# A change to a kernel

A Trainium2 kernel in raw Bass. Each change is traced through the code before it is run; then its result is given, and at the end why.

## The inputs

From the reference program:

~~~python
D_MODEL = 1024
BATCH = 1
SEQ = 512
DEPTH = 1
ATTN_HEAD_DIM = 64
ATTN_WIDTH = D_MODEL // 2
ATTN_HEADS = ATTN_WIDTH // ATTN_HEAD_DIM
GLA_HEADS = 4
GLA_VAL_WIDTH = D_MODEL // 2
GLA_KEY_WIDTH = GLA_VAL_WIDTH // 2
GLA_DK = GLA_KEY_WIDTH // GLA_HEADS
GLA_DV = GLA_VAL_WIDTH // GLA_HEADS
GLA_GATE_RANK = 16
GLA_TAU = 16.0
GLA_CHUNK = 64
MIX_WIDTH = ATTN_WIDTH + GLA_VAL_WIDTH
IN_SPLITS = (ATTN_WIDTH, ATTN_WIDTH, ATTN_WIDTH,
             GLA_KEY_WIDTH, GLA_KEY_WIDTH, GLA_VAL_WIDTH, GLA_VAL_WIDTH, 2 * GLA_GATE_RANK)
IN_WIDTH = sum(IN_SPLITS)
DILATED_BRANCHES = ((128, 1), (512, 4), (2048, 16))
HALF_SPAN = 64
T5_BUCKETS = 32
T5_MAX_DISTANCE = 1024
NEG_INF = -1e30
N_EXPERTS = 32
TOP_K = 4
D_FF = D_MODEL
SWIGLU_LIMIT = 7.0
SWIGLU_ALPHA = 1.702
MOE_BLOCK = 128
NORM_EPS = 1e-5
kernel_name = "hybrid_dilated_attn_gla_moe_encoder"
_drawn_inputs = setup_inputs
def setup_inputs(seed: int = 0) -> dict:
    key = jax.random.key(seed)
    ks = jax.random.split(key, 20)
    f32 = jnp.float32
    nrm = lambda k, shape, s: jax.random.normal(k, shape, f32) * s
    return {
        "x": nrm(ks[0], (BATCH, SEQ, D_MODEL), 1.0),
        "norm1_g": 1.0 + nrm(ks[1], (DEPTH, D_MODEL), 0.02),
        "w_in": nrm(ks[2], (DEPTH, D_MODEL, IN_WIDTH), D_MODEL ** -0.5),
        "rel_bias": nrm(ks[3], (T5_BUCKETS, ATTN_HEADS), 0.5),
        "gla_wg_fwd": nrm(ks[4], (DEPTH, GLA_GATE_RANK, GLA_KEY_WIDTH), GLA_GATE_RANK ** -0.5),
        "gla_bg_fwd": nrm(ks[5], (DEPTH, GLA_KEY_WIDTH), 0.1),
        "gla_wg_bwd": nrm(ks[6], (DEPTH, GLA_GATE_RANK, GLA_KEY_WIDTH), GLA_GATE_RANK ** -0.5),
        "gla_bg_bwd": nrm(ks[7], (DEPTH, GLA_KEY_WIDTH), 0.1),
        "gla_norm_g": 1.0 + nrm(ks[8], (DEPTH, GLA_VAL_WIDTH), 0.02),
        "w_out": nrm(ks[9], (DEPTH, MIX_WIDTH, D_MODEL), MIX_WIDTH ** -0.5),
        "norm2_g": 1.0 + nrm(ks[10], (DEPTH, D_MODEL), 0.02),
        "router_w": nrm(ks[11], (DEPTH, D_MODEL, N_EXPERTS), D_MODEL ** -0.5),
        "router_b": nrm(ks[12], (DEPTH, N_EXPERTS), 0.01),
        "moe_w1": nrm(ks[13], (DEPTH, N_EXPERTS, D_MODEL, 2 * D_FF), D_MODEL ** -0.5),
        "moe_b1": nrm(ks[14], (DEPTH, N_EXPERTS, 2 * D_FF), 0.01),
        "moe_w2": nrm(ks[15], (DEPTH, N_EXPERTS, D_FF, D_MODEL), D_FF ** -0.5),
        "moe_b2": nrm(ks[16], (DEPTH, N_EXPERTS, D_MODEL), 0.01),
        "final_g": 1.0 + nrm(ks[17], (D_MODEL,), 0.02),
    }
def setup_inputs(seed=0):
    import zlib
    import numpy as np
    out = dict(_drawn_inputs(seed))
    spreads = {}
    factors = {'moe_b1': 8.0, 'moe_b2': 8.0, 'final_g': 2.874}
    for name, (base, spread) in spreads.items():
        noise = np.random.default_rng([zlib.crc32(name.encode()), seed]).standard_normal(out[name].shape)
        drawn = base * np.exp(spread * noise) if base else spread * noise
        out[name] = __import__('jax').numpy.asarray(drawn.astype(out[name].dtype))
    for name, factor in factors.items():
        out[name] = (out[name] * factor).astype(out[name].dtype)
    return out
~~~

## The kernel

This version passes the check below. Parts that the changes do not touch are left out, as marked.

~~~python
from contextlib import ExitStack
import numpy as np
import concourse.bass as bass
from concourse import mybir
F32 = mybir.dt.float32
I32 = mybir.dt.int32
U32 = mybir.dt.uint32
ALU = mybir.AluOpType
ACT = mybir.ActivationFunctionType
AX = mybir.AxisListType
P = 128
D, SEQ = 1024, 512
NT, NK = SEQ // P, D // P
# ... lines 14 to 22 left out
E, TOPK, FF = 32, 4, 1024
NF = FF // P
LIMIT, ALPHA = 7.0, 1.702
SLOTS = 96
GR = 32
NG = SLOTS // GR
NJ = P // GR
# ... lines 30 to 32 left out
OV_COLS = E * THR
COLS = E + OV_COLS + 1
PAD = 4096
NEG = -1e30
REL = 1024
TW = SEQ + 3 * P
CI, CU, CO, CIO = 0, 128, 256, 384
# ... lines 40 to 46 stand in the diff
    i = np.arange(SLOTS)
    return GR * (i // GR) + 8 * (i % 4) + i % GR // 4
def shape_constants():
    cf, cl = np.zeros((P, NCF), np.float32), np.zeros((P, NG * P), np.float32)
    p = np.arange(P)
    cf[:, CI:CI + P] = np.eye(P)
    cf[:, CU:CU + P] = np.triu(np.ones((P, P)), 1)
    cf[:, CO:CO + P] = 1.0
    cf[:, CIO:CTH] = np.arange(E)
# ... lines 56 to 61 stand in the diff
    s, c = np.arange(P)[:, None], np.arange(P)[None, :]
    same = s // CH == c // CH
# ... lines 64 to 66 left out
    rel = (SEQ - 1) - np.arange(REL)
# ... lines 68 to 124 left out
def encoder_block(nc, x, norm1_g, norm2_g, bg_f, bg_b, gla_g, w_in, rel_bias, wg_f, wg_b, w_out, router_w, router_b,
                  w1, b1, w2, b2, final_g, const_f, const_late, const_i, const_rel, out):
    ctx = ExitStack()
    def sem(name):
        return ctx.enter_context(nc.semaphore(name))
    SIZE = 53208
    RING = 40960
    mem = ctx.enter_context(nc.sbuf_tensor("mem", [P, SIZE], F32))
    def view(at, *shape, parts=P, dt=F32):
        n = int(np.prod(shape))
        assert at + n <= SIZE
        a = mem[0:parts, at:at + n]
        if dt is not F32:
            a = a.bitcast(dt)
        if len(shape) == 2:
            a = a.rearrange("p (a b) -> p a b", a=shape[0])
        if len(shape) == 3:
            a = a.rearrange("p (a b c) -> p a b c", a=shape[0], b=shape[1])
        if len(shape) == 4:
            a = a.rearrange("p (a b c d) -> p a b c d", a=shape[0], b=shape[1], c=shape[2])
        return a
    W1 = [view(16384 * q, NK, 2 * FF) for q in range(2)]
    W2 = view(32768, NF, D)
# ... lines 148 to 164 left out
    ST = view(o_ga, 4, NCH, DV)
# ... lines 166 to 171 left out
    at = o_qd
    def take(n):
        nonlocal at
        at += n
        return at - n
# ... lines 177 to 187 left out
    assert at <= o_ks, at
    X = view(RING, NT, D)
    o_l = RING
# ... lines 191 to 197 stand in the diff
    JUNK = view(o_t, D)
    ABS = [view(o_t + 512 * q, 2, 2, P) for q in range(2)]
    HN = [view(o_t + D * q, D) for q in range(2)]
    HT = [view(o_t + 2048 + NK * P * q, NK, P) for q in range(2)]
    XG = view(o_t, NG, D // NJ)
    XT = view(o_t + 768, NG, NK, GR)
    at = o_t + 4096
    OH0 = [view(at + 2 * COLS * (t % NG) + 2 * E + SLOTS * (t // NG), SLOTS) for t in range(NT)]
    SEL = [view(at + 2 * COLS * g + 2 * E + 2 * SLOTS, P) for g in range(NG)]
    TAB = view(at, NG, COLS, 2)
    TABI = view(take(2 * NG * COLS), NG, COLS, 2, dt=I32)
    T96 = view(take(2 * E), 2 * E, parts=SLOTS)
    CMP = view(take(E * THR), E, THR)
    NB, BE = view(take(E), E), view(take(E), E)
    PAIR = view(take(HALF), HALF, parts=GR)
# ... lines 213 to 225 stand in the diff
    AV = view(o_av, NT, 512)
    MSK = view(o_av, 2, 512)
    o_wg, o_zt, o_gz = take(512), take(512), take(256)
    WGt, ZT = view(o_wg, 2, 256), view(o_zt, SEQ)
    win["gz"] = view(o_gz, NK, 32)
# ... lines 231 to 237 stand in the diff
    VT = view(take(NV), NV)
    EG = view(take(32), 4, NCH)
    ssq = view(take(NT * 2), NT, 2)
    st4 = view(take(NT), NT)
    st16 = view(take(16), NT, HG)
    mx4, den4, rden = (view(take(16), 4, NT) for _ in range(3))
    MX = view(take(NT * 8), NT, 8)
    IX = view(take(NT * 8), NT, 8, dt=U32)
    IXF = view(take(NT * TOPK), NT, TOPK)
# ... lines 247 to 257 stand in the diff
    o_pay = take(NT * TOPK * 2)
    PAY, PAYI = view(o_pay, NT, TOPK, 2), view(o_pay, NT, TOPK, 2, dt=I32)
    DST = view(take(NT * TOPK), NT * TOPK, dt=I32)
    OVC = view(take(TOPK * THR), TOPK, THR)
    OV, SA, NO = (view(take(TOPK), TOPK) for _ in range(3))
    EMAP = view(take(64), 64, parts=1, dt=I32)
    CMAP = view(take(64), 64, parts=1, dt=I32)
    PAIRS = view(take(3), 3, parts=1, dt=I32)
    assert at <= o_ci + 2 * P, at
# ... lines 267 to 283 stand in the diff
    emptied, before = [], []
    count, last = {"v": 0, "a": 0}, {}
    for j, (_, e, b) in enumerate(jobs):
# ... lines 287 to 292 left out
    def bank_of(name):
        return bank[jobs[index[name]][2]]
# ... lines 295 to 309 left out
    s_ms = sem("pool_memset")
    ch_v, ch_a = sem("vector_chain"), sem("scalar_chain")
    s_var, s_sq, s_sd = sem("variance_ready"), sem("squares_summed"), sem("root_taken")
# ... lines 313 to 326 left out
    s_tabr, s_acc0 = sem("table_ready"), sem("residual_stored")
    s_emap, s_cmap, s_pay = sem("block_count_ready"), sem("block_maps_ready"), sem("overflow_entries_ready")
    s_tz, s_ov, s_ovl = sem("overflow_table_zero"), sem("overflow_stored"), sem("overflow_loaded")
# ... lines 330 to 335 stand in the diff
    s_oh0, s_g2q = sem("first_onehot_ready"), sem("norm2_quarters_loaded")
    s_b1, s_b1p = sem("b1_loaded"), sem("b1_spread")
    s_hf, s_sig, s_act = sem("hidden_full"), sem("sigmoid_ready"), sem("act_ready")
    s_gi, s_gc, s_si = sem("glu_input_ready"), sem("gates_copied"), sem("rows_ready")
    s_at, s_yf, s_yn = sem("act_t_ready"), sem("y_full"), sem("y_ready")
    s_b2, s_b2p, s_yb = sem("b2_loaded"), sem("b2_spread"), sem("y_with_b2_ready")
    s_yl = [sem(f"sum{t}_loaded") for t in range(NT)]
    s_fin, s_out, s_fg, s_sum = sem("final_ready"), sem("out_stored"), sem("final_g_loaded"), sem("final_root_inverted")
    s_row, s_vl, s_ohl = sem("token_row_loaded"), sem("last_tokens_copied"), sem("last_onehot_ready")
# ... lines 345 to 351 stand in the diff
        return engine.value_load(PAIRS[0:1, n:n + 1], min_val=(2, E // 2 - 1, E // 2 - 3)[n], max_val=E // 2 + HALF)
    block = ctx.enter_context(nc.Block())
    @block.sync
    def _(sp):
# ... lines 356 to 364 left out
        sp.dma_start(CF[:, P:NCF], const_f[:, P:NCF]).then_inc(s_const, 16)
# ... lines 366 to 374 left out
        sp.dma_start(G2, bass.AP(norm2_g.tensor, 0, [[0, P], [1, D]])).then_inc(s_rw, 16)
        sp.dma_start(RB, bass.AP(router_b.tensor, 0, [[0, P], [1, E]])).then_inc(s_rw, 16)
# ... lines 377 to 380 left out
        def static_w2(f, e):
            sp.dma_start(W2[:, 4 * f:4 * f + 4, :],
                         w2[e].rearrange("(p f) n -> p f n", f=NF)[:, 4 * f:4 * f + 4, :]).then_inc(s_w2[f], 16)
# ... lines 384 to 389 left out
        for j in range(NJ):
            sp.dma_start(G2Q[GR * j:GR * (j + 1), :], bass.AP(norm2_g.tensor, j * (D // NJ), [[0, GR], [1, D // NJ]])).then_inc(s_g2q, 16)
        for g in range(NG):
# ... lines 393 to 399 stand in the diff
            quarter = slice(512 * t, 512 * (t + 1))
            sp.dma_start(W1[1][:, NK - 2:NK, quarter],
# ... lines 402 to 404 left out
            sp.wait_ge(s_hn, t + 1)
            sp.dma_start(hn_d[t * P:(t + 1) * P, :], HN[t % 2]).then_inc(s_hst[t], 16)
# ... lines 407 to 412 stand in the diff
        def load_w1(q, k, e):
            sp.dma_start(W1[q][:, 2 * k:2 * k + 2, :],
                         w1[bass.ds(e, 1), :, :].rearrange("e (p k) n -> (e p) k n", k=NK)[:, 2 * k:2 * k + 2, :]
                         ).then_inc(s_w1[q][k], 16)
        def load_w2(f, e):
            sp.dma_start(W2[:, 4 * f:4 * f + 4, :],
                         w2[bass.ds(e, 1), :, :].rearrange("e (p f) n -> (e p) f n", f=NF)[:, 4 * f:4 * f + 4, :]
                         ).then_inc(s_w2[f], 16)
        def reload(i, q, place):
            e1 = sp.value_load(EMAP[0:1, bass.ds(2 * i + (q + 1), 1)], min_val=0, max_val=E - 1)
            e2 = sp.value_load(EMAP[0:1, bass.ds(2 * i + (q + 2), 1)], min_val=0, max_val=E - 1)
            for k in range(NK // 2 + 1):
                if k == place:
                    for f in range(2):
                        sp.wait_ge(s_used, 2 * USES * i + (USES * q + NK // 2 + f + 1))
                        load_w2(f, e1)
                if k < NK // 2:
                    if k < place:
                        sp.wait_ge(s_used, 2 * USES * i + (USES * q + k + 1))
                    load_w1(q, k, e2)
        early = loaded(sp, N_EARLY)
        with sp.Fori(0, early) as i:
            for q in range(2):
                reload(i, q, NK // 2)
            sp.wait_ge(s_cmap, 2)
# ... lines 438 to 440 left out
        sp.wait_ge(s_used, 2 * USES * pairs + NK // 2)
        sp.dma_start(ROW, bass.AP(const_rel.tensor, 33 * REL, [[0, P], [1, SEQ]])).then_inc(s_row, 16)
        sp.dma_start(FG, bass.AP(final_g.tensor, 0, [[0, P], [1, D]])).then_inc(s_fg, 16)
        e1 = sp.value_load(EMAP[0:1, bass.ds(2 * pairs + 1, 1)], min_val=0, max_val=E - 1)
# ... lines 445 to 451 stand in the diff
            sp.wait_ge(s_fin, t + 1)
            sp.dma_start(out[t * P:(t + 1) * P, :], XF[:, t, :]).then_inc(s_out, 16)
        sp.wait_ge(s_out, 16 * NT)
    @block.tensor
    def _(pe):
# ... lines 457 to 462 left out
        def full(name, ins):
            assert index[name] == done[0], (name, jobs[done[0]])
            done[0] += 1
            ins.then_inc(bank_full, 1)
# ... lines 467 to 594 left out
        def gla_out(t):
# ... lines 596 to 603 left out
            parts = [(d, half) for d in range(2) for half in range(2)
# ... lines 605 to 731 left out
            full(("x0", r // 2), first_tokens(u, r))
        b = begin(("rep",))
# ... lines 734 to 740 stand in the diff
            for j in range(NJ):
# ... lines 742 to 754 stand in the diff
        def expert(i, q, groups):
            pe.wait_ge(s_xt, 2 * NG * i + (NG * q + NG))
            for k in range(NK - LATE):
# ... lines 758 to 761 left out
                if k % 2:
                    m.then_inc(s_used, 1)
            pe.wait_ge(s_w1[q][NK // 2 - 1], 16 * i + (16 + 16 * (NT - 1) * q))
            for r in range(groups):
                for k in range(NK - LATE, NK):
                    m = hidden(q, r, k)
                    if r == groups - 1 and k % 2 and (groups == NG or k < NK - 1):
                        m.then_inc(s_used, 1)
                if r < NG - 1:
# ... lines 771 to 791 stand in the diff
        with pe.Fori(0, full_pairs) as i:
            expert(i, 0, NG)
            expert(i, 1, NG)
        with pe.Fori(full_pairs, pairs + 1) as i:
# ... lines 796 to 819 stand in the diff
        pool.memset(held, 0.0).then_inc(s_ms, 1)
        pool.memset(EPSt, EPS).then_inc(s_ms, 1)
        pool.memset(DUM, 1.0).then_inc(s_ms, 1)
        pool.memset(RX, 1.0).then_inc(s_ms, 1)
        pool.memset(WGt, 0.0).then_inc(s_ms, 1)
        pool.wait_ge(s_ms, 5)
# ... lines 826 to 829 left out
        pool.memset(MSK, 1.0).then_inc(s_ms, 1)
        pool.wait_ge(s_ms, 6)
        pool.memset(MSK[:, 0, bass.ds(0, NCH, CH)], 0.0).then_inc(s_ms, 1)
        pool.memset(MSK[:, 1, bass.ds(CH - 1, NCH, CH)], 0.0).then_inc(s_ms, 1)
        pool.wait_ge(s_b, 4)
        pool.memset(AB, 0.0).then_inc(s_zero, 1)
        def hold(n):
# ... lines 837 to 843 stand in the diff
        def directions_added(t):
            wait_empty(pool, ("at", t, 0), ("at", t, 1))
            if t >= 2:
                wait_full(pool, ("o", t - 2, 1))
            both = slice(2 * (t % 2), 2 * (t % 2) + 2)
            pool.tensor_tensor(ABS[t % 2].rearrange("p q f c -> p (q f) c"),
                               AB_PARTS[:, both, :, 0, :].rearrange("p q f c -> p (q f) c"),
                               AB_PARTS[:, both, :, 1, :].rearrange("p q f c -> p (q f) c"), ALU.add).then_inc(s_abs, 1)
        for t in range(NT):
            directions_added(t)
# ... lines 854 to 864 stand in the diff
                pool.indirect_dma_start(out=XG[:, r, :], out_offset=None, in_=quarters,
                                        in_offset=bass.IndirectOffsetOnAxis(GI[:, r:r + 1], 0),
                                        bounds_check=last_row, oob_is_err=False).then_inc(s_gath, 16)
        def normed(t):
            for n in range(2):
                half = slice(n * 512, (n + 1) * 512)
                wait_empty(pool, ("wo", t, n))
                pool.tensor_tensor(HN[t % 2][:, half], X[:, t, half], G2[:, half], ALU.mult).then_inc(s_hx, 1)
        def overflow(t):
            pool.wait_ge(s_pay, t + 1)
            hold(NG + 1 + t)
            for a in range(TOPK):
                pool.indirect_dma_start(out=tab_d.ap(), out_offset=bass.IndirectOffsetOnAxis(DST[:, TOPK * t + a:TOPK * t + a + 1], 0),
                                        in_=PAYI[:, t, a, :], in_offset=None, bounds_check=last_entry,
                                        oob_is_err=False).then_inc(s_ov, 16)
# ... lines 880 to 889 left out
        pool.memset(TABI[:, :, COLS - 1, :], 0).then_inc(s_idx, 1)
        pool.wait_ge(s_hst[2], 16)
# ... lines 892 to 930 stand in the diff
            ins.then_inc(bank_empty["a"], 1)
        def plain(name, dst, scale=1.0):
            wait_full(act, name)
            emptied_by(act.activation(dst, bank_of(name)[:, :], ACT.Copy, scale=scale))
        def by_tiles(name, k, scale=1.0):
            wait_full(act, name)
            emptied_by(act.activation(MIX[:, k // 4, :, k % 4, :], bank_of(name)[:, :].rearrange("p (t b) -> p t b", t=NT), ACT.Copy,
                                      scale=scale))
        def mean_root(t, done):
            act.wait_ge(s_sq, done)
            act.activation(st4[:, t:t + 1], st4[:, t:t + 1], ACT.Sqrt, bias=EPSt, scale=1.0 / D).then_inc(s_sd, 1)
# ... lines 942 to 944 left out
        act.dma_start(ident, const_f[:, 0:P]).then_inc(s_ident, 16)
        for src, at_row in ((norm1_g, V1), (norm2_g, V2), (bg_f, VB), (bg_b, VB + 2), (gla_g, VG)):
            act.dma_start(VRW[at_row:at_row + src.shape[0], :], src).then_inc(s_vec, 16)
        act.wait_ge(s_ms, 3)
        act.activation(DUM[:, 0:1], DUM[:, 1:2], ACT.Sqrt)
        for t in range(NT):
            act.wait_ge(s_x[t], 16)
            act.activation(JUNK, X[:, t, :], ACT.Square, accum_out=st4[:, t:t + 1]).then_inc(s_sq, 1)
            mean_root(t, t + 1)
        for t in range(1, NT):
            wait_empty(act, ("vec",))
            wait_full(act, ("nT", t, 1))
            for c in range(4):
                k = 4 + c
                ins = act.activation(NTt[:, k, t * P:(t + 1) * P], bank_of(("nT", t, 1))[:, c * P:(c + 1) * P], ACT.Copy,
                                     scale=VT[:, V1 + k:V1 + k + 1])
# ... lines 961 to 970 left out
        def bias_rows(h):
            act.dma_start(TB[:, h % 4, :], bass.AP(rel_d, h * REL, [[1, P], [1, TW]])).then_inc(s_tb[h % 4], 16)
# ... lines 973 to 1002 left out
        def probs(i, t):
            act.wait_ge(s_neg, NT * i + t + 1)
            for h in (2 * i, 2 * i + 1):
                act.activation(LP[h][:, t, :], LP[h][:, t, :], ACT.Exp, bias=mx4[:, h % 4, t:t + 1],
                               accum_out=den4[:, h % 4, t:t + 1]).then_inc(s_p, 1)
# ... lines 1008 to 1053 left out
        def squares(t, n):
            wait_empty(act, ("wo", t, n))
            act.wait_ge(s_sq, NT + 2 * t + n)
            act.activation(JUNK2, X[:, t, n * 512:(n + 1) * 512], ACT.Square,
                           accum_out=ssq[:, t, n:n + 1]).then_inc(s_sq, 1)
# ... lines 1059 to 1062 left out
        def top_exp(t):
            act.wait_ge(s_exg, t + 1)
            act.activation(GT[:, t, :], GT[:, t, :], ACT.Exp, accum_out=g4[:, t:t + 1]).then_inc(s_exr, 1)
        for t in range(NT):
# ... lines 1067 to 1078 left out
            act.activation(HN[t % 2], HN[t % 2], ACT.Copy, scale=st4[:, t:t + 1]).then_inc(s_hn, 1)
# ... lines 1080 to 1083 left out
        act.wait_ge(s_cmap, 2)
        pairs = loaded(act, N_PAIRS)
        with act.Fori(0, 2 * pairs + 2) as g:
# ... lines 1087 to 1104 stand in the diff
            act.activation(JUNKF, XF[:, t, :], ACT.Square, accum_out=st4[:, t:t + 1]).then_inc(s_sq, 1)
            mean_root(t, NT + 2 * NT + t + 1)
    @block.vector
    def _(v):
        chain = [0]
        def link(ins):
            chain[0] += 1
            ins.then_inc(ch_v, 1)
            v.wait_ge(ch_v, chain[0])
        def emptied_by(ins):
            ins.then_inc(bank_empty["v"], 1)
# ... lines 1116 to 1119 left out
        def normalized(t):
            v.wait_ge(s_sd, t + 1)
            link(v.reciprocal(st4[:, t:t + 1], st4[:, t:t + 1]))
            v.tensor_scalar(XN[:, t, :], X[:, t, :], st4[:, t:t + 1], None, ALU.mult).then_inc(s_xn, 1)
# ... lines 1124 to 1190 left out
        def states(i):
# ... lines 1192 to 1196 left out
            for q, n in enumerate(order):
                add = bank_of(("ds", i, n % 2))[:, (n // 2) * DV:(n // 2 + 1) * DV]
                to = n - 1 if back else n + 1
                if q == 0:
                    ins = v.tensor_copy(ST[:, i, to, :], add)
                else:
                    ins = v.scalar_tensor_tensor(ST[:, i, to, :], ST[:, i, n, :], EG[:, i, n:n + 1], add,
# ... lines 1204 to 1235 left out
        def masked(t):
            for par in range(2):
# ... lines 1238 to 1240 left out
                for fc in range(2):
                    ins = v.copy_predicated(
# ... lines 1243 to 1282 left out
        io = CF[:, CIO:CIO + E]
        after_slots = CF[:, CSN:CSN + SLOTS].unsqueeze(1).to_broadcast([P, TOPK, SLOTS])
# ... lines 1285 to 1291 stand in the diff
                                       X[:, t, n * 512:(n + 1) * 512], ALU.add))
        def variance(t):
            v.wait_ge(s_sq, NT + 2 * t + 2)
            v.tensor_scalar(st4[:, t:t + 1], ssq[:, t, 0:1], ssq[:, t, 1:2], 1.0 / D, ALU.add, ALU.mult).then_inc(s_var, 1)
        def inverse(t):
            v.wait_ge(s_sd, NT + 2 + t)
            v.reciprocal(st4[:, t:t + 1], st4[:, t:t + 1]).then_inc(s_rs, 1)
# ... lines 1299 to 1317 left out
        def slotted(t):
# ... lines 1319 to 1325 left out
            v.tensor_scalar(OH0[t], CF[:, CSN:CSN + SLOTS], RK, st4[:, t:t + 1],
                            ALU.is_equal, ALU.mult).then_inc(s_oh0, 1)
# ... lines 1328 to 1370 left out
        def linked(*some):
            for ins in some:
                ins.then_inc(ch_v, 1)
            chain[0] += len(some)
            v.wait_ge(ch_v, chain[0])
# ... lines 1376 to 1395 left out
        v.tensor_scalar(PAIRS[:, N_EARLY:N_EARLY + 1], FULL[0:1, :], float(rest), PNL[0:1, 0:1],
                        ALU.is_equal, ALU.add).then_inc(s_emap, 1)
        v.tensor_scalar(PAIRS[:, N_PAIRS:N_PAIRS + 1], FULL[0:1, :], float(rest), PNE[0:1, 0:1],
                        ALU.is_equal, ALU.add).then_inc(s_emap, 1)
# ... lines 1400 to 1403 left out
        emptied_by(v.tensor_tensor(XG[:, 0:2, :], bank_of(("x0", 0))[:, :].rearrange("p (r n) -> p r n", r=2),
                                   G2Q.unsqueeze(1).to_broadcast([P, 2, D // NJ]), ALU.mult))
        wait_full(v, ("x0", 1))
        emptied_by(v.tensor_tensor(XG[:, 2, :], bank_of(("x0", 1))[:, 0:D // NJ], G2Q, ALU.mult))
        wait_empty(v, ("x0", 1))
        tokens_turned()
# ... lines 1410 to 1416 stand in the diff
               v.tensor_scalar(SHIFT, FULL, 2.0, float(1 - 2 * rest), ALU.mult, ALU.add),
               v.scalar_tensor_tensor(DIF, NTH, -1.0, FEW, ALU.add, ALU.subtract),
               v.tensor_tensor(OVE, wide(BE[0:GR, :], E), BLK.unsqueeze(2).to_broadcast([GR, 2, E]), ALU.is_le))
# ... lines 1420 to 1444 left out
        linked(v.tensor_tensor(COLS_IN[:, 2:4, 0], REST, OM, ALU.add))
        linked(v.transpose(ROWS_OUT.rearrange("p a b -> p (a b)"), COLS_IN.rearrange("p a b -> p (a b)")))
        lines = ROWS_OUT[0:1, :, :].rearrange("p (m a) b -> p m (a b)", m=2)
        v.tensor_copy(EMAP[:, 4:64], lines[:, 0, 4:64]).then_inc(s_cmap, 1)
        v.tensor_copy(CMAP[:, 4:64], lines[:, 1, 4:64]).then_inc(s_cmap, 1)
        def next_b1():
# ... lines 1451 to 1458 stand in the diff
        before_loop = chain[0]
        with v.Fori(0, 2 * pairs + 2) as g:
            steps = [0]
            def step(ins):
                steps[0] += 1
                ins.then_inc(ch_v, 1)
                v.wait_ge(ch_v, STEPS * g + before_loop + steps[0])
            v.wait_ge(s_b1p, g + 1)
            def clamp(r):
                if r < NG - 1:
                    v.wait_ge(s_hf, 2 * g + r + 1)
                else:
                    v.wait_ge(s_used, USES * g + NK // 2)
# ... lines 1472 to 1478 left out
            def swiglu(r):
# ... lines 1480 to 1482 left out
                v.transpose(ATT[:, r, :, :], ACTV[:, r, :].rearrange("p (i f) -> p f i", f=NF)).then_inc(s_at, 1)
            for r in range(NG):
                clamp(r)
                swiglu(r)
            v.wait_ge(s_b1, 16 * g + 32)
# ... lines 1488 to 1527 stand in the diff
        total(2)
        total(3)
# ... lines 1530 to 1532 left out
def kernel(**inputs):
    import concourse.bacc as bacc
    from concourse.bass_utils import run_bass_kernel_spmd
    cf, cl, ci, oh = shape_constants()
# ... lines 1537 to 1554 left out
~~~

## The check

Each version is built for the chip and then run in the instruction-level simulator with its race detector on. The run must end, and the outputs must be finite and agree with the reference within bounds. A version can fail by a data race, a semaphore race, a deadlock, NaN or inf, wrong values, a read of memory that it has not written, or a refusal by the build. The simulator fills memory that was never written with NaN and refuses most reads of bytes that still belong to an earlier tile.

## Change 1, to the kernel above

~~~diff
--- before.py
+++ after.py
@@ -40,7 +40,8 @@
 CTH = CIO + E
 CTK = CTH + THR
 CJ = CTK + NT
-CSN = CJ + 1
+CJP = CJ + 1
+CSN = CJP + 1
 NCF = CSN + SLOTS
 V1, V2, VB, VG, NV = 0, 8, 16, 20, 24
 def ranks_of_slots():
@@ -56,6 +57,7 @@
     cf[:, CTH:CTK] = SLOTS * np.arange(1, THR + 1)
     cf[:, CTK:CJ] = NJ * (P * np.arange(NT)[None, :] + p[:, None] - PAD)
     cf[:, CJ] = NJ * PAD + p // GR
+    cf[:, CJP] = NJ * PAD + 2 * (p // (2 * GR))
     cf[:, CSN:NCF] = ranks_of_slots() + 1
     for g in range(NG):
         cl[:, g * P:(g + 1) * P] = p[:, None] == GR * g + p[None, :] % GR
@@ -191,7 +193,7 @@
     HB = view(o_l, NG, 2 * FF // NJ)
     SGM = view(o_l + 1536, NG, FF // NJ)
     ACTV = view(o_l + 2304, NG, FF // NJ)
-    YB = view(o_l + 2304, NG, D // NJ)
+    YB, YB3 = view(o_l + 2304, D // 2), view(o_l + 2304 + D // 2, D // NJ)
     ATT = view(o_l + 3072, NG, NF, GR)
     o_t = RING + 4096
     TB = view(o_t, 4, TW)
@@ -213,13 +215,15 @@
     BLK = view(take(2), 2, parts=GR)
     PN, PN2, PNE, PNL, FULL, FULL2, FIRST, SHIFT = (view(take(1), 1, parts=GR) for _ in range(8))
     REST, OF, OM, OU, UNKNOWN, USED = (view(take(2), 2, parts=GR) for _ in range(6))
-    YN = view(o_t + 2048, NG, D // NJ)
-    z = o_t + 2816
+    YN, YN3 = view(o_t + 2048, D // 2), view(o_t + 2048 + D // 2, D // NJ)
+    TABP, TABPI = view(o_t + 2816, COLS, 2), view(o_t + 2816, COLS, 2, dt=I32)
+    B2T, B2T3 = view(o_t + 1536, D // 2), view(o_t + 3202, D // NJ)
+    B2Q = view(o_t + 3584, D // 2)
+    z = o_t + 3202
     MANY, NTH, FEW, DIF, ORD = (view(z + E * n, E - 4, parts=GR) for n in range(5))
     WHO = view(z + 160, 2, E - 4, parts=GR)
     OVE = view(z + 224, 2, E, parts=GR)
-    COLS_IN, ROWS_OUT = view(z + 288, 4, GR, parts=GR), view(z + 416, 4, GR, parts=GR)
-    assert z + 544 <= o_t + 4 * TW
+    assert z + 288 <= o_t + 3584
     assert at <= o_t + 4 * TW + 2048, at
     at = o_t + 4 * TW + 2048
     o_av = o_t + 4 * TW
@@ -231,7 +235,8 @@
     SQT = view(o_zt, SEQ)
     G2Q = view(o_zt, D // NJ)
     B1Q, B1T = view(o_wg, 2 * FF // NJ), view(o_zt, 2 * FF // NJ)
-    B2Q, B2T = view(o_gz, D // NJ), view(o_t + 1536, D // NJ)
+    COLS_IN, ROWS_OUT = view(o_zt + 256, 4, GR, parts=GR), view(o_zt + 384, 4, GR, parts=GR)
+    B2Q3 = view(o_gz, D // NJ)
     CF = view(take(NCF), NCF)
     o_ci = take(2 * P)
     CIt = view(o_ci, 2 * P, dt=I32)
@@ -247,11 +252,11 @@
     GT = view(take(NT * TOPK), NT, TOPK)
     g4 = view(take(NT), NT)
     RA = view(take(NT * TOPK), NT * TOPK)
-    CJI = view(take(1), 1, dt=I32)
+    CJI, CJPI = (view(take(1), 1, dt=I32) for _ in range(2))
     RB = view(take(E), E)
     held = view(take(3 + NG + NT), 3 + NG + NT)
-    GI, SI = (view(take(NG), NG, dt=I32) for _ in range(2))
-    GTC, VL = view(take(NG), NG), view(take(NG), NG)
+    GI, SI = view(take(NG), NG, dt=I32), view(take(2), 2, dt=I32)
+    GTC, VL = view(take(2), 2), view(take(1), 1)
     EPSt, DUM = view(take(1), 1), view(take(4), 4)
     assert at <= SIZE, at
     at = o_ci
@@ -267,17 +272,18 @@
     XF = view(0, NT, D)
     FG = view(4096, D)
     JUNKF = view(5120, D)
-    OHL, ROW = view(6144, NG, SEQ), view(6144 + NG * SEQ, SEQ)
+    OHL, ROW = view(6144, SEQ), view(6144 + SEQ, SEQ)
     ident = CF[:, CI:CI + P]
     ones = CF[:, CO:CO + P]
     above = CF[:, CU:CU + P]
     thr = CF[:, CTH:CTH + THR].unsqueeze(1)
     banks = ctx.enter_context(nc.psum_tensor("banks", [P, 8 * 512], F32))
     bank = [banks[:, 512 * i:512 * (i + 1)] for i in range(8)]
-    WIDE = banks[:, 1024:3072].rearrange("p (j n) -> p j n", j=NJ)[:, :, 0:D // NJ]
+    LAST = [banks[:, 512 * b:512 * b + D] for b in (0, 6, 4, 2)]
     rel_d = nc.dram_tensor("rel_d", [HA, REL], F32)
     hn_d = nc.dram_tensor("hn_d", [SEQ, D], F32)
     sum_d = nc.dram_tensor("sum_d", [SEQ * NJ, D // NJ], F32)
+    halves_d = bass.AP(sum_d, 0, [[D // NJ, SEQ * NJ - 1], [1, D // 2]])
     tab_d = nc.dram_tensor("tab_d", [SLOTS * OV_COLS, 2], I32)
     jobs = pre_jobs()
     index = {name: j for j, (name, _, _) in enumerate(jobs)}
@@ -330,6 +336,7 @@
     s_w1 = [[sem(f"w1_{'ab'[q]}{k}_loaded") for k in range(NK // 2)] for q in range(2)]
     s_w2 = [sem(f"w2_half{f}_loaded") for f in range(2)]
     s_used = sem("weight_slot_used")
+    s_pad = sem("last_column_cleared")
     s_idx, s_gath, s_yst = sem("indices_copied"), sem("tokens_gathered"), sem("y_added")
     s_xt = sem("xt_ready")
     s_sel = sem("spread_loaded")
@@ -345,7 +352,6 @@
     s_add, s_tot = sem("last_block_turned"), sem("total_ready")
     USES = NK // 2 + 2
     LATE = 3
-    LAST = ((2, 3, 4, 5), (6, 7, 0, 1), (6, 7, 0, 1), (2, 3, 4, 5))
     STEPS = 9
     N_FULL, N_PAIRS, N_EARLY = 0, 1, 2
     def loaded(engine, n):
@@ -393,7 +399,7 @@
             sp.dma_start(SEL[g], const_late[:, g * P:(g + 1) * P]).then_inc(s_sel, 16)
         sp.wait_ge(s_tz, 16)
         sp.dma_start(B1Q[::GR, :], b1[0, :].rearrange("(j n) -> j n", j=NJ)).then_inc(s_b1, 16)
-        sp.dma_start(B2Q[::GR, :], b2[0, :].rearrange("(j n) -> j n", j=NJ)).then_inc(s_b2, 16)
+        sp.dma_start(B2Q3[::GR, :], b2[0, :].rearrange("(j n) -> j n", j=NJ)).then_inc(s_b2, 16)
         rows = sum_d.ap().rearrange("(t p j) n -> t p (j n)", p=P, j=NJ)
         for t in range(NT):
             wait_full(sp, ("wo", t, 1))
@@ -407,6 +413,8 @@
             sp.dma_start(rows[t], X[:, t, :]).then_inc(s_acc0, 16)
         static_w2(1, 0)
         wait_full(sp, ("tab",))
+        for h in range(2):
+            sp.dma_start(B2Q[2 * GR * h:2 * GR * (h + 1):GR, :], bass.AP(b2.tensor, h * (D // 2), [[0, 2], [1, D // 2]])).then_inc(s_b2, 16)
         static_w1(1, 2, 1)
         sp.wait_ge(s_emap, 3)
         pairs = loaded(sp, N_PAIRS)
@@ -445,7 +453,7 @@
         for f in range(2):
             sp.wait_ge(s_used, 2 * USES * pairs + (NK // 2 + f + 1))
             load_w2(f, e1)
-        sp.wait_ge(s_yst, 96 * pairs + 48)
+        sp.wait_ge(s_yst, 64 * pairs + 32)
         for t in range(NT):
             sp.dma_start(XF[:, t, :], rows[t]).then_inc(s_yl[t], 16)
         for t in range(NT):
@@ -734,7 +742,10 @@
         wait_empty(pe, ("tab",))
         pe.wait_ge(s_sel, 16 * NG)
         for g in range(NG):
-            m = pe.matmul(b[:, g * 2 * E:(g + 1) * 2 * E], SEL[g][0:SLOTS, :], T96, start=True, stop=True)
+            pe.matmul(b[:, g * 2 * E:(g + 1) * 2 * E], SEL[g][0:SLOTS, :], T96, start=True, stop=True)
+        for h in range(2):
+            m = pe.matmul(b[2 * GR * h:2 * GR * (h + 1), NG * 2 * E:(NG + 1) * 2 * E], ident[0:SLOTS, 0:2 * GR], T96,
+                          start=True, stop=True)
         full(("rep",), m)
         assert done[0] == len(jobs)
         def hidden(q, r, k):
@@ -742,13 +753,18 @@
                 m = pe.matmul(bank[r][GR * j:GR * (j + 1), :], XT[:, r, k, :],
                               W1[q][:, k, 512 * j:512 * (j + 1)], start=k == 0, stop=k == NK - 1)
             return m
-        def product(r, f2):
-            for c in range(2):
+        def pair_product(half):
+            for f in range(4 * half, 4 * half + 4):
+                for c in range(NJ):
+                    h, r = c // 2, c % 2
+                    m = pe.matmul(bank[3][GR * c:GR * (c + 1), :], ATT[:, r, f, :], W2[:, f, 512 * h:512 * (h + 1)],
+                                  start=f == 0, stop=f == NF - 1, skip_group_check=True)
+            return m
+        def third_product(half):
+            for f in range(4 * half, 4 * half + 4):
                 for j in range(NJ):
-                    m = pe.matmul(bank[3 + r][GR * j:GR * (j + 1), 0:256],
-                                  ATT[:, r, 2 * f2 + c, :], W2[:, 2 * f2 + c, 256 * j:256 * (j + 1)],
-                                  start=f2 == 0 and c == 0, stop=f2 == NF // 2 - 1 and c == 1,
-                                  skip_group_check=True)
+                    m = pe.matmul(bank[4][GR * j:GR * (j + 1), 0:256], ATT[:, 2, f, :], W2[:, f, 256 * j:256 * (j + 1)],
+                                  start=f == 0, stop=f == NF - 1, skip_group_check=True)
             return m
         def also():
             return pe.matmul(bank[7][:, 0:4], ident, ident[:, 0:4], start=True, stop=True, skip_group_check=True)
@@ -771,21 +787,20 @@
                     m.then_inc(s_hf, 1)
             if groups < NG:
                 also().then_inc(s_used, 1)
-            for r, f in (((0, 0), (1, 0), (0, 1), (2, 0), (1, 1), (2, 1)) if groups == NG else
-                         ((0, 0), (1, 0), (0, 1), (1, 1))):
-                if f == 0:
-                    pe.wait_ge(s_at, 2 * NG * i + (NG * q + r + 1))
-                if r == 0:
-                    pe.wait_ge(s_w2[f], 32 * i + (16 * q + 16))
-                product(r, 2 * f)
-                m = product(r, 2 * f + 1)
-                if f == 1 and r < NG - 1:
+            pe.wait_ge(s_at, 2 * NG * i + (NG * q + 2))
+            for half in range(2):
+                pe.wait_ge(s_w2[half], 32 * i + (16 * q + 16))
+                m = pair_product(half)
+                if half:
                     m.then_inc(s_yf, 1)
-                elif r == groups - 1:
+                elif groups < NG:
                     m.then_inc(s_used, 1)
-            if groups < NG:
-                also().then_inc(s_used, 1)
-                pe.wait_ge(s_at, 2 * NG * i + (NG * q + NG))
+                if half == 0 or groups < NG:
+                    pe.wait_ge(s_at, 2 * NG * i + (NG * q + NG))
+                if groups == NG:
+                    third_product(half).then_inc(s_used, 1)
+                elif half:
+                    also().then_inc(s_used, 1)
         pe.wait_ge(s_emap, 3)
         full_pairs = loaded(pe, N_FULL)
         pairs = loaded(pe, N_PAIRS)
@@ -796,24 +811,18 @@
             expert(i, 0, NG)
             expert(i, 1, NG - 1)
         pe.wait_ge(s_yl[0], 16)
-        for j in range(NJ):
-            if j:
-                pe.wait_ge(s_yb, 2 * NG * pairs + (NG + j))
-            pe.matmul(bank[LAST[0][j]][:, 0:D // NJ], ident, XF[:, 0, j * (D // NJ):(j + 1) * (D // NJ)],
-                      start=True, stop=False, skip_group_check=True)
-        pe.wait_ge(s_ohl, NG - 1)
+        for h in range(2):
+            half = slice(512 * h, 512 * (h + 1))
+            pe.matmul(LAST[0][:, half], ident, XF[:, 0, half], start=True, stop=False, skip_group_check=True)
+        pe.wait_ge(s_ohl, 1)
+        pe.wait_ge(s_yn, 4 * pairs + 3)
         for t in range(NT):
             if t == 2:
-                pe.wait_ge(s_tot, 1)
-            if t == 3:
-                pe.wait_ge(s_fin, 1)
-            for r in range(NG - 1):
-                if t == 0:
-                    pe.wait_ge(s_yn, 2 * NG * pairs + (NG + r + 1))
-                for j in range(NJ):
-                    m = pe.matmul(bank[LAST[t][j]][:, 0:D // NJ], OHL[GR * j:GR * (j + 1), r, t * P:(t + 1) * P],
-                                  YN[GR * j:GR * (j + 1), r, :], start=t > 0 and r == 0, stop=r == NG - 2,
-                                  skip_group_check=True)
+                pe.wait_ge(s_yb, 4 * pairs + 4)
+            for h in range(2):
+                r = slice(2 * GR * h, 2 * GR * (h + 1))
+                m = pe.matmul(LAST[t][:, 512 * h:512 * (h + 1)], OHL[r, t * P:(t + 1) * P], YN[r, :], start=t > 0, stop=True,
+                              skip_group_check=True)
             m.then_inc(s_add, 1)
     @block.gpsimd
     def _(pool):
@@ -837,7 +846,7 @@
             pool.tensor_tensor(held[:, 2 + n:3 + n], held[:, 0:1], held[:, 1:2], ALU.add)
         wait_full(pool, ("gate", 3))
         pool.memset(B1Q, 0.0).then_inc(s_ms, 1)
-        pool.memset(B2Q, 0.0).then_inc(s_ms, 1)
+        pool.memset(B2Q3, 0.0).then_inc(s_ms, 1)
         pool.wait_ge(s_ms, 10)
         pool.dma_start(tab_d.ap().rearrange("(s c) v -> s (c v)", s=SLOTS), B1Q[0:SLOTS, 0:2 * OV_COLS].bitcast(I32)).then_inc(s_tz, 16)
         pool.wait_ge(s_tz, 16)
@@ -854,11 +863,9 @@
         last_row = pool.to_reg(SEQ * NJ - 1)
         last_entry = pool.to_reg(SLOTS * OV_COLS - 1)
         quarters = hn_d.ap().rearrange("t (j n) -> (t j) n", j=NJ)
-        def rows_of(dst, column):
-            return pool.tensor_tensor(dst, TABI[:, :, column, 0:1].rearrange("p a b c -> p (a b c)"),
-                                      CJI.to_broadcast([P, NG]), ALU.add)
         def gather(column, copied):
-            rows_of(GI, column).then_inc(s_idx, 1)
+            pool.tensor_tensor(GI, TABI[:, :, column, 0:1].rearrange("p a b c -> p (a b c)"),
+                               CJI.to_broadcast([P, NG]), ALU.add).then_inc(s_idx, 1)
             pool.wait_ge(s_idx, copied)
             hold(NG)
             for r in range(NG):
@@ -892,39 +899,52 @@
         pool.wait_ge(s_hst[3], 16)
         pool.wait_ge(s_tabr, 1)
         pool.wait_ge(s_xt, NG)
+        pool.memset(TABPI[:, COLS - 1, :], 0).then_inc(s_pad, 1)
         gather(slice(1, 2), 2)
         overflow(3)
         pool.wait_ge(s_ov, 16 * NT * TOPK)
         for j in range(NJ):
             pool.dma_start(TABI[GR * j:GR * (j + 1), :, E:COLS - 1, :],
                            tab_d.ap().rearrange("(g i c) v -> i g c v", g=NG, i=GR)).then_inc(s_ovl, 16)
-        pool.wait_ge(s_ovl, 16 * NJ)
+        for h in range(2):
+            pool.dma_start(TABPI[2 * GR * h:2 * GR * (h + 1), E:COLS - 1, :],
+                           tab_d.ap().rearrange("(s c) v -> s c v", s=SLOTS)[0:2 * GR]).then_inc(s_ovl, 16)
+        pool.wait_ge(s_ovl, 16 * (NJ + 2))
+        pool.wait_ge(s_pad, 1)
+        pool.wait_ge(s_tabr, 3)
         pool.wait_ge(s_cmap, 2)
         pool.wait_ge(s_acc0, 16 * NT)
         pool.wait_ge(s_emap, 3)
         pairs = loaded(pool, N_PAIRS)
+        def gates(column):
+            pool.tensor_copy(GTC[:, 0:1], TABP[:, bass.ds(column, 1), 1:2].rearrange("p b c -> p (b c)")).then_inc(s_gc, 1)
+            pool.tensor_copy(GTC[:, 1:2], TAB[:, 2, bass.ds(column, 1), 1:2].rearrange("p b c -> p (b c)")).then_inc(s_gc, 1)
         with pool.Fori(0, 2 * pairs + 1) as g:
             column = pool.value_load(CMAP[0:1, bass.ds(g, 1)], min_val=0, max_val=COLS - 1)
-            pool.tensor_copy(GTC, TAB[:, :, bass.ds(column, 1), 1:2].rearrange("p a b c -> p (a b c)")).then_inc(s_gc, 1)
-            rows_of(SI, bass.ds(column, 1)).then_inc(s_si, 1)
+            gates(column)
+            pool.tensor_tensor(SI[:, 0:1], TABPI[:, bass.ds(column, 1), 0:1].rearrange("p b c -> p (b c)"), CJPI, ALU.add).then_inc(s_si, 1)
+            pool.tensor_tensor(SI[:, 1:2], TABI[:, 2, bass.ds(column, 1), 0:1].rearrange("p b c -> p (b c)"), CJI, ALU.add).then_inc(s_si, 1)
             column = pool.value_load(CMAP[0:1, bass.ds(g + 2, 1)], min_val=0, max_val=COLS - 1)
             pool.wait_ge(s_xt, NG * g + 2 * NG)
             gather(bass.ds(column, 1), g + 3)
-            pool.wait_ge(s_si, g + 1)
-            for r in range(NG):
-                pool.wait_ge(s_yn, NG * g + r + 1)
-                hold(r)
-                pool.indirect_dma_start(out=sum_d.ap(), out_offset=bass.IndirectOffsetOnAxis(SI[:, r:r + 1], 0),
-                                        in_=YN[:, r, :], in_offset=None, bounds_check=last_row, oob_is_err=False,
-                                        compute_op=ALU.add).then_inc(s_yst, 16)
-            pool.wait_ge(s_yst, 48 * g + 48)
+            pool.wait_ge(s_si, 2 * g + 2)
+            pool.wait_ge(s_yn, 2 * g + 1)
+            hold(0)
+            pool.indirect_dma_start(out=halves_d, out_offset=bass.IndirectOffsetOnAxis(SI[:, 0:1], 0),
+                                    in_=YN, in_offset=None, bounds_check=last_row, oob_is_err=False,
+                                    compute_op=ALU.add).then_inc(s_yst, 16)
+            pool.wait_ge(s_yn, 2 * g + 2)
+            hold(1)
+            pool.indirect_dma_start(out=sum_d.ap(), out_offset=bass.IndirectOffsetOnAxis(SI[:, 1:2], 0),
+                                    in_=YN3, in_offset=None, bounds_check=last_row, oob_is_err=False,
+                                    compute_op=ALU.add).then_inc(s_yst, 16)
+            pool.wait_ge(s_yst, 32 * g + 32)
         column = pool.value_load(CMAP[0:1, bass.ds(2 * pairs + 1, 1)], min_val=0, max_val=COLS - 1)
-        pool.tensor_copy(GTC, TAB[:, :, bass.ds(column, 1), 1:2].rearrange("p a b c -> p (a b c)")).then_inc(s_gc, 1)
-        pool.tensor_copy(VL, TABI[:, :, bass.ds(column, 1), 0:1].rearrange("p a b c -> p (a b c)")).then_inc(s_vl, 1)
+        gates(column)
+        pool.tensor_copy(VL, TABPI[:, bass.ds(column, 1), 0:1].rearrange("p b c -> p (b c)")).then_inc(s_vl, 1)
         pool.wait_ge(s_row, 16)
         pool.wait_ge(s_vl, 1)
-        for r in range(NG - 1):
-            pool.tensor_scalar(OHL[:, r, :], ROW, VL[:, r:r + 1], None, ALU.is_equal).then_inc(s_ohl, 1)
+        pool.tensor_scalar(OHL, ROW, VL, None, ALU.is_equal).then_inc(s_ohl, 1)
     @block.scalar
     def _(act):
         def emptied_by(ins):
@@ -1087,18 +1107,22 @@
             following = act.value_load(EMAP[0:1, bass.ds(g + 1, 1)], min_val=0, max_val=E - 1)
             act.wait_ge(s_b1p, g + 1)
             act.dma_start(B1Q[::GR, :], b1[bass.ds(following, 1), :].rearrange("e (j n) -> (e j) n", j=NJ)).then_inc(s_b1, 16)
-            act.wait_ge(s_b2p, g + 1)
-            act.dma_start(B2Q[::GR, :], b2[bass.ds(following, 1), :].rearrange("e (j n) -> (e j) n", j=NJ)).then_inc(s_b2, 16)
+            act.wait_ge(s_b2p, 2 * g + 2)
+            act.dma_start(B2Q3[::GR, :], b2[bass.ds(following, 1), :].rearrange("e (j n) -> (e j) n", j=NJ)).then_inc(s_b2, 16)
+            for h in range(2):
+                act.dma_start(B2Q[2 * GR * h:2 * GR * (h + 1):GR, :],
+                              b2[bass.ds(following, 1), 512 * h:512 * (h + 1)].to_broadcast([2, D // 2])).then_inc(s_b2, 16)
             for r in range(NG):
                 act.wait_ge(s_gi, NG * g + r + 1)
                 act.activation(SGM[:, r, :], HB[:, r, 0:512:2], ACT.Sigmoid, scale=ALPHA).then_inc(s_sig, 1)
-            act.wait_ge(s_gc, g + 1)
-            for r in range(NG):
-                act.wait_ge(s_yb, NG * g + r + 1)
-                act.activation(YN[:, r, :], YB[:, r, :], ACT.Copy, scale=GTC[:, r:r + 1]).then_inc(s_yn, 1)
+            act.wait_ge(s_gc, 2 * g + 2)
+            act.wait_ge(s_yb, 2 * g + 1)
+            act.activation(YN, YB, ACT.Copy, scale=GTC[:, 0:1]).then_inc(s_yn, 1)
+            act.wait_ge(s_yb, 2 * g + 2)
+            act.activation(YN3, YB3, ACT.Copy, scale=GTC[:, 1:2]).then_inc(s_yn, 1)
         act.activation(DUM[:, 2:3], DUM[:, 1:2], ACT.Sqrt)
         act.wait_ge(s_add, 1)
-        act.activation(JUNKF.rearrange("p (j n) -> p j n", j=NJ), WIDE, ACT.Square, accum_out=st4[:, 0:1]).then_inc(s_sq, 1)
+        act.activation(JUNKF, LAST[0], ACT.Square, accum_out=st4[:, 0:1]).then_inc(s_sq, 1)
         mean_root(0, NT + 2 * NT + 1)
         for t in range(1, NT):
             act.wait_ge(s_tot, t)
@@ -1285,7 +1309,8 @@
         v.tensor_copy(EMAP[:, 0:4], CF[0:1, CIO:CIO + 4]).then_inc(ch_v, 1)
         v.tensor_copy(CMAP[:, 0:4], CF[0:1, CIO:CIO + 4]).then_inc(ch_v, 1)
         v.tensor_copy(CJI, CF[:, CJ:CJ + 1]).then_inc(ch_v, 1)
-        chain[0] += 3
+        v.tensor_copy(CJPI, CF[:, CJP:CJP + 1]).then_inc(ch_v, 1)
+        chain[0] += 4
         def added(t, n):
             wait_full(v, ("wo", t, n))
             emptied_by(v.tensor_tensor(X[:, t, n * 512:(n + 1) * 512], bank_of(("wo", t, n))[:, :],
@@ -1410,7 +1435,10 @@
         wait_full(v, ("rep",))
         rows = bank_of(("rep",))[:, 0:NG * 2 * E].rearrange("p (g e v) -> p g e v", g=NG, v=2)
         v.tensor_copy(TABI[:, :, 0:E, 0], rows[:, :, :, 0]).then_inc(s_tabr, 1)
-        emptied_by(v.tensor_copy(TAB[:, :, 0:E, 1], rows[:, :, :, 1]))
+        v.tensor_copy(TAB[:, 2, 0:E, 1], rows[:, 2, :, 1]).then_inc(s_tabr, 1)
+        both = bank_of(("rep",))[:, NG * 2 * E:(NG + 1) * 2 * E].rearrange("p (e v) -> p e v", v=2)
+        v.tensor_copy(TABPI[:, 0:E, 0], both[:, :, 0]).then_inc(s_tabr, 1)
+        emptied_by(v.tensor_copy(TABP[:, 0:E, 1], both[:, :, 1]))
         overflowing(u)
         linked(v.tensor_scalar(FULL2, FULL, 2.0, None, ALU.mult),
                v.tensor_scalar(FIRST, FULL, float(rest), None, ALU.add),
@@ -1451,8 +1479,11 @@
             v.stream_shuffle(B1T, B1Q, [0] * GR).then_inc(s_b1p, 1)
         v.wait_ge(s_b1, 16)
         next_b1()
-        v.wait_ge(s_b2, 16)
-        v.stream_shuffle(B2T, B2Q, [0] * GR).then_inc(s_b2p, 1)
+        def next_b2():
+            v.stream_shuffle(B2T, B2Q, [0] * GR).then_inc(s_b2p, 1)
+            v.stream_shuffle(B2T3, B2Q3, [0] * GR).then_inc(s_b2p, 1)
+        v.wait_ge(s_b2, 48)
+        next_b2()
         v.wait_ge(s_acc0, 16 * NT)
         v.wait_ge(s_cmap, 2)
         pairs = loaded(v, N_PAIRS)
@@ -1488,40 +1519,26 @@
             v.wait_ge(s_gath, 16 * NG * g + 16 * NG)
             tokens_turned()
             next_b1()
-            v.wait_ge(s_b2, 16 * g + 32)
-            for r in range(NG):
-                if r < 2:
-                    v.wait_ge(s_yf, 2 * g + r + 1)
-                else:
-                    v.wait_ge(s_used, USES * g + USES)
-                    v.wait_ge(s_at, NG * g + NG)
-                v.tensor_tensor(YB[:, r, :], bank[3 + r][:, 0:256], B2T,
-                                ALU.add).then_inc(s_yb, 1)
-            v.wait_ge(s_yb, NG * g + NG)
+            v.wait_ge(s_b2, 48 * g + 96)
+            v.wait_ge(s_yf, g + 1)
+            v.tensor_tensor(YB, bank[3][:, :], B2T, ALU.add).then_inc(s_yb, 1)
+            v.wait_ge(s_used, USES * g + USES)
+            v.tensor_tensor(YB3, bank[4][:, 0:256], B2T3, ALU.add).then_inc(s_yb, 1)
+            v.wait_ge(s_yb, 2 * g + 2)
             v.tensor_copy(DUM[:, 0:1], DUM[:, 1:2])
-            v.stream_shuffle(B2T, B2Q, [0] * GR).then_inc(s_b2p, 1)
+            next_b2()
             assert steps[0] == STEPS
         def final_norm(t):
             st = st4[:, t:t + 1]
             v.wait_ge(s_sd, 2 * NT + 2 + t)
             v.reciprocal(st, st).then_inc(s_sum, 1)
             v.wait_ge(s_sum, t + 1)
-            if t == 0:
-                quarters = [a.rearrange("p (j n) -> p j n", j=NJ) for a in (XF[:, t, :], FG)]
-                v.scalar_tensor_tensor(quarters[0], WIDE, st, quarters[1], ALU.mult, ALU.mult).then_inc(s_fin, 1)
-            else:
-                v.scalar_tensor_tensor(XF[:, t, :], XF[:, t, :], st, FG, ALU.mult, ALU.mult).then_inc(s_fin, 1)
+            whole = LAST[0] if t == 0 else XF[:, t, :]
+            v.scalar_tensor_tensor(XF[:, t, :], whole, st, FG, ALU.mult, ALU.mult).then_inc(s_fin, 1)
         def total(t):
             v.wait_ge(s_yl[t], 16)
             v.wait_ge(s_add, t + 1)
-            if t == NT - 1:
-                whole = XF[:, t, :].rearrange("p (j n) -> p j n", j=NJ)
-                ins = v.tensor_tensor(whole, whole, WIDE, ALU.add)
-            else:
-                for j in range(NJ):
-                    part = XF[:, t, j * (D // NJ):(j + 1) * (D // NJ)]
-                    ins = v.tensor_tensor(part, part, bank[LAST[t][j]][:, 0:D // NJ], ALU.add)
-            ins.then_inc(s_tot, 1)
+            v.tensor_tensor(XF[:, t, :], XF[:, t, :], LAST[t], ALU.add).then_inc(s_tot, 1)
         v.wait_ge(s_fg, 16)
         total(1)
         final_norm(0)
~~~

### Trace

Step 1. The hunks in order.
- Constants: CJP is added, so CSN and NCF move by 1. `cf[:, CJP]` = 4·PAD + 2·(p//64).
- Views: YB, YN, B2T and B2Q split into a 512-column pair part and a 256-column third part. TABP/TABPI are new. z moves to o_t+3202. COLS_IN/ROWS_OUT move to o_zt+256 and +384. CJPI is new; SI, GTC, VL and OHL shrink.
- LAST is now bank pairs (0,1), (6,7), (4,5), (2,3). `halves_d` is an overlapping view of sum_d. `s_pad` is new.
- sync: three b2 loads; the s_yst wait becomes 64·pairs+32.
- tensor: two extra "rep" matmuls; pair_product (bank 3) and third_product (bank 4); a new tail.
- gpsimd: TABPI fill, gates, two scatters, one OHL.
- scalar and vector: matching counts, next_b2, simpler totals.

Step 2. Space. B2T3 starts at o_t+3202 and TABP at o_t+2816. The gap of 386 = 2·193 fits COLS = 32+160+1 if THR is 5; THR's line is left out. From o_t: XG 0–768, XT 768–1536, B2T 1536–2048, YN 2048–2560, YN3 2560–2816, TABP 2816–3202, B2T3 3202–3458, B2Q 3584–4096, TAB from 4096. z+288 = 3490 meets its assert. At the tail: NCF +1, CJPI +1, SI −1, GTC −1, VL −2, so the total shrinks by 2.

Step 3. Is old data in the new places still wanted? TABP and B2Q lie on HT (2048–4096). The B2Q load follows `wait_full(sp, ("tab",))`, and TABPI's copies follow `wait_full(v, ("rep",))`. Both jobs depend on the routing that HT feeds. B2Q's unloaded rows hold HT[1] values, so next_b2's full-height read meets written bytes. B2Q3 keeps its memset, and the s_ms count stays 10.

Step 4. COLS_IN/ROWS_OUT now lie in B1T (o_zt, 512 columns). The EMAP and CMAP copies read ROWS_OUT, then `next_b1()` shuffles over it with only an s_b1 wait between. Is that a race? All are Vector instructions, reads first and the write later. The Trainium skill's VectorE page says the next op does not start until the pipe empties and warns only about read-after-write, so a write-after-read in one queue is ordered. B2T3 over z is the same kind, with linked waits in front. G2Q ends at +256, clear of COLS_IN.

Step 5. "rep". Columns 192–256 of the bank take two outputs at partitions 0–63 and 64–127, K=96, M=64: `ident[0:SLOTS, 0:2 * GR]`. So partition 64h+m holds slot m. Every group is start and stop in one matmul, so the cleared bits hurt nothing. s_tabr now reaches 3 from one in-order engine. Pool's wait for 1 covers TABI, and its wait for 3 covers TAB[2] and TABPI. TABP's gate copy comes fourth, and s_cmap, from a later Vector instruction, covers it.

Step 6. The overflow load writes TABPI[64h:64h+64, E:COLS-1, :], shape [64,160,2], from `"(s c) v -> s c v"` cut to [64,160,2]. Element count and order agree: 320 contiguous words per slot. The two shapes have the same rank. The memset of column 192 is disjoint, and s_ovl reaches 16·6, as awaited.

Step 7. Scatter indices. TABPI holds 4·(tok−4096). Adding CJPI gives 4·tok+2h. With rows 256 apart the start is 1024·tok+512h, which is right. Token 511, h=1 gives 2046, ending at 2046·256+512 = 524288, the tensor's end. An empty slot gives 16384 > 2047 and is skipped. Only even rows are named, so the overlapping view yields no repeated bytes. The multiplier is taken to be the view's row step; the printed code does not show how the builder derives it. The second scatter names other tokens, and `s_yst, 32 * g + 32` closes the trip.

Step 8. Products. In bank 3, quadrant c has h=c//2, r=c%2: ATT[:, r, f, :] (M=32) by W2[:, f, 512h:] (N=512). Each quadrant's start clears only that quadrant's bits, as the PSUM page measures, so the four interleaved groups survive. B2Q rows 0,32 hold half 0 and rows 64,96 half 1, matching.

Step 9. s_used per expert must be 6. Full: k=1,3,5,7 give 4, third(0) 5, third(1) 6. Short: k=1,3,5 give 3, also() 4, pair(0) 5, also() 6. The W2 reload waits at 5 and 6 follow the last use of each half in both forms. s_yf rises once, and `v.wait_ge(s_yf, g + 1)` agrees.

Step 10. Bank reuse. pair(0) of the next block waits for s_at, emitted by Vector after its bank 3 and 4 reads. Vector reads bank 3 while PE is in bank 4, and also() is in bank 7. The removed Vector s_at wait is covered: PE takes s_at = NG before the sixth s_used.

Step 11. Loop counts. At g=0, s_b2p 2 frees B2Q; three loads bring s_b2 from 48 to 96, and Vector waits for 96. A middle trip g=3 waits for 240 = 48·5. Last, g=2·pairs+1: s_gc 4·pairs+4, and gates after the loop supplies the last two. s_yb ends at 4·pairs+4 and s_yn at 4·pairs+4. YN is rewritten only after the next gates, which follow s_yst. ACTV rewrites YB's bytes; Scalar issues the next sigmoid after its YN copies, though Vector's wait there is left out. STEPS loses nothing, because the removed lines held no step().

Step 12. Tail. PE waits for s_yn 4·pairs+3, so bank 3 was read; `s_yb, 4 * pairs + 4` frees bank 4 before t=2. The two K=64 row tiles write different banks for each t, so the two-row-tile rule is kept. OHL compares ROW with VL from TABPI, so both halves pick the right tokens. Dropping group 2 suits the short last block. Banks no longer repeat, so the removed s_tot and s_fin waits guarded nothing that remains. total and final_norm take one PSUM input each. sync's wait is 32·(2·pairs+1), which agrees.

Step 13. Weighing. No printed count, index or bank fails. The open risk is the row step of halves_d in step 7 (wrong values). The riskiest new access is the paired scatter through halves_d, closed by `cf[:, CJP] = NJ * PAD + 2 * (p // (2 * GR))` and the 32·g+32 wait. The forecast is a pass, with wrong values as the likeliest failure.

Verdict before the run: it passes the check (chance of passing: 66 in 100).

### Result

The version was refused by the build.

~~~text
AssertionError: indirect_dma_start: the indexed AP [[256, 2047], [1, 512]] (in_ when in_offset is given, out when out_offset is given) must be contiguous. The chip reads each indexed row at base + index * (product of the sizes after the offset axis) and ignores the AP's strides. Index a contiguous view instead, for example flatten the tensor and multiply the indices by the real row stride.
  line 1569, in kernel: encoder_block(nc, *args)
  line 827, in encoder_block: @block.gpsimd
  line 933, in _: pool.indirect_dma_start(out=halves_d, out_offset=bass.IndirectOffsetOnAxis(SI[:, 0:1], 0),
~~~

## Why change 1 failed

Another version passed the same check. Against the failing version (the hunks that bear on the fault; 4 others are left out):

~~~diff
--- before.py
+++ after.py
@@ -57,7 +57,7 @@
     cf[:, CTH:CTK] = SLOTS * np.arange(1, THR + 1)
     cf[:, CTK:CJ] = NJ * (P * np.arange(NT)[None, :] + p[:, None] - PAD)
     cf[:, CJ] = NJ * PAD + p // GR
-    cf[:, CJP] = NJ * PAD + 2 * (p // (2 * GR))
+    cf[:, CJP] = 2 * PAD + p // (2 * GR)
     cf[:, CSN:NCF] = ranks_of_slots() + 1
     for g in range(NG):
         cl[:, g * P:(g + 1) * P] = p[:, None] == GR * g + p[None, :] % GR
@@ -283,7 +283,6 @@
     rel_d = nc.dram_tensor("rel_d", [HA, REL], F32)
     hn_d = nc.dram_tensor("hn_d", [SEQ, D], F32)
     sum_d = nc.dram_tensor("sum_d", [SEQ * NJ, D // NJ], F32)
-    halves_d = bass.AP(sum_d, 0, [[D // NJ, SEQ * NJ - 1], [1, D // 2]])
     tab_d = nc.dram_tensor("tab_d", [SLOTS * OV_COLS, 2], I32)
     jobs = pre_jobs()
     index = {name: j for j, (name, _, _) in enumerate(jobs)}
@@ -861,6 +860,7 @@
         for t in range(NT):
             directions_added(t)
         last_row = pool.to_reg(SEQ * NJ - 1)
+        last_half = pool.to_reg(SEQ * 2 - 1)
         last_entry = pool.to_reg(SLOTS * OV_COLS - 1)
         quarters = hn_d.ap().rearrange("t (j n) -> (t j) n", j=NJ)
         def gather(column, copied):
@@ -922,16 +922,19 @@
         with pool.Fori(0, 2 * pairs + 1) as g:
             column = pool.value_load(CMAP[0:1, bass.ds(g, 1)], min_val=0, max_val=COLS - 1)
             gates(column)
-            pool.tensor_tensor(SI[:, 0:1], TABPI[:, bass.ds(column, 1), 0:1].rearrange("p b c -> p (b c)"), CJPI, ALU.add).then_inc(s_si, 1)
+            pool.tensor_copy(VL, TABPI[:, bass.ds(column, 1), 0:1].rearrange("p b c -> p (b c)")).then_inc(s_vl, 1)
             pool.tensor_tensor(SI[:, 1:2], TABI[:, 2, bass.ds(column, 1), 0:1].rearrange("p b c -> p (b c)"), CJI, ALU.add).then_inc(s_si, 1)
             column = pool.value_load(CMAP[0:1, bass.ds(g + 2, 1)], min_val=0, max_val=COLS - 1)
             pool.wait_ge(s_xt, NG * g + 2 * NG)
             gather(bass.ds(column, 1), g + 3)
+            pool.wait_ge(s_vl, g + 1)
+            hold(2)
+            pool.tensor_scalar(SI[:, 0:1], VL, 0.5, CF[:, CJP:CJP + 1], ALU.mult, ALU.add).then_inc(s_si, 1)
             pool.wait_ge(s_si, 2 * g + 2)
             pool.wait_ge(s_yn, 2 * g + 1)
             hold(0)
-            pool.indirect_dma_start(out=halves_d, out_offset=bass.IndirectOffsetOnAxis(SI[:, 0:1], 0),
-                                    in_=YN, in_offset=None, bounds_check=last_row, oob_is_err=False,
+            pool.indirect_dma_start(out=sum_d.ap().rearrange("(t h) n -> t (h n)", h=2), out_offset=bass.IndirectOffsetOnAxis(SI[:, 0:1], 0),
+                                    in_=YN, in_offset=None, bounds_check=last_half, oob_is_err=False,
                                     compute_op=ALU.add).then_inc(s_yst, 16)
             pool.wait_ge(s_yn, 2 * g + 2)
             hold(1)
~~~

The change builds an overlapping view: `halves_d = bass.AP(sum_d, 0, [[D // NJ, SEQ * NJ - 1], [1, D // 2]])`, that is [[256, 2047], [1, 512]]. Rows start 256 elements apart and are 512 long, so the view is not contiguous. It goes in as the indexed side, `out=halves_d, out_offset=bass.IndirectOffsetOnAxis(SI[:, 0:1], 0)`, and the builder asserts on that call.

The deciding rule comes from the message: an indexed row lies at base + index × the product of the sizes after the offset axis, and the strides are ignored. That product is 512. The change's index, 4·tok + 2h from `NJ * PAD + 2 * (p // (2 * GR))`, would address 2048·tok + 1024·h, where 1024·tok + 512·h is wanted. So the numbers are wrong under that rule as well as the view.

The repair cures it. `sum_d.ap().rearrange("(t h) n -> t (h n)", h=2)` is a contiguous [1024, 512] view. The index becomes 0.5·(4·tok − 4·4096) + 2·4096 + h = 2·tok + h, through `VL, 0.5, CF[:, CJP:CJP + 1]` and `2 * PAD + p // (2 * GR)`. `last_half` bounds it at 1023, and an empty slot gives 8192 or 8193 and is skipped.

On a chip. The build refuses this version, so no program exists and nothing reaches a chip.

The trace in hindsight. Step 7 reached the line and passed over it. It said "The multiplier is taken to be the view's row step; the printed code does not show how the builder derives it", yet still called the address "right". Step 13 then kept it only as a wrong-values risk. The printed pair [[256, …], [1, 512]] shows step 256 against row length 512, so a multiplier taken from sizes gives twice the wanted offset. The other indexed accesses, such as `out=sum_d.ap()` and `quarters`, are contiguous; only this one depends on strides. The rule itself is on no skill page.

Step 6's load did not stop the build: it went past that load and stopped only at the later line 933, and no printed hunk of the repair changes it.

Step 4 leaned on the pipe-drain sentence for the shuffle over `ROWS_OUT`. The Trainium skill's VectorE page adds that a next op which is not held starts earlier, so that closing was too strong. No run of this version reached that place.

To carry over. When a change indexes a DRAM tensor through a hand-built access pattern in an indirect DMA, compare the row step with the product of the sizes after the offset axis.
